# Split-precision scores for the sample queries in the stick-breaking attention

A Trainium2 kernel in Tile, reviewed for correctness before it was run.

## The reference

~~~python
import jax, jax.numpy as jnp
from jax import lax
import numpy as np
D_MODEL = 2048
BATCH = 1
SEQ = 256
DEPTH = 1
DEC_BATCH = 1
DEC_SEQ = 64
PAST_LEN = 256
CHUNK = 64
Q_BLOCK = 128
SB_HEAD_DIM = 128
SB_HEADS = D_MODEL // 256
SB_WIDTH = SB_HEADS * SB_HEAD_DIM
SGU_GROUP_DIM = 128
SGU_GROUPS = D_MODEL // 256
SGU_WIDTH = SGU_GROUPS * SGU_GROUP_DIM
SGU_LEN = 128
D_FF = -(-8 * D_MODEL // (3 * 256)) * 256
IN_COLS = 3 * SB_WIDTH + 2 * SGU_WIDTH + 2 * D_MODEL
EPS = 1e-6
kernel_name = "stickbreak_sgu_hybrid_stream_step"
def rmsnorm(x, g):
    x32 = x.astype(jnp.float32)
    y = x32 * lax.rsqrt(jnp.mean(x32 * x32, axis=-1, keepdims=True) + EPS)
    return (y * g.astype(jnp.float32)).astype(x.dtype)
def stick_breaking_block(q_blk, q_pos, k, v, k_pos):
    z = jnp.einsum('bqhd,bkhd->bhqk', q_blk.astype(jnp.float32), k.astype(jnp.float32)) * (SB_HEAD_DIM ** -0.5)
    mask = k_pos[None, :] < q_pos[:, None]
    log_beta = jax.nn.log_sigmoid(z)
    log_stay = jnp.where(mask, jax.nn.log_sigmoid(-z), 0.0)
    log_rest = lax.cumsum(log_stay, axis=3, reverse=True) - log_stay
    w = jnp.where(mask, jnp.exp(log_beta + log_rest), 0.0)
    o = jnp.einsum('bhqk,bkhd->bqhd', w, v.astype(jnp.float32))
    return o.astype(q_blk.dtype)
def stick_breaking_prompt(q, k, v):
    B, S = q.shape[0], q.shape[1]
    nb = S // Q_BLOCK
    pos = jnp.arange(S)
    qb = q.reshape(B, nb, Q_BLOCK, SB_HEADS, SB_HEAD_DIM).transpose(1, 0, 2, 3, 4)
    pb = pos.reshape(nb, Q_BLOCK)
    out = lax.map(lambda a: stick_breaking_block(a[0], a[1], k, v, pos), (qb, pb))
    return out.transpose(1, 0, 2, 3, 4).reshape(B, S, SB_HEADS, SB_HEAD_DIM)
def stick_breaking_sample(q, k_new, v_new, cache_k_l, cache_v_l):
    past = cache_k_l.shape[1]
    t = q.shape[1]
    k = jnp.concatenate([cache_k_l, k_new], axis=1)
    v = jnp.concatenate([cache_v_l, v_new], axis=1)
    return stick_breaking_block(q, past + jnp.arange(t), k, v, jnp.arange(past + t))
def spatial_gate(u, vn, w_s, b_s):
    B, T = vn.shape[0], vn.shape[1]
    L = min(T, SGU_LEN)
    nb = T // L
    c = jnp.arange(L) // CHUNK
    mask = c[None, :] <= c[:, None]
    w = jnp.where(mask, w_s[:, :L, :L], 0.0)
    vg = vn.reshape(B, nb, L, SGU_GROUPS, SGU_GROUP_DIM)
    s = jnp.einsum('gts,bnsgc->bntgc', w, vg) + b_s[:, :L].T[None, None, :, :, None]
    return u * s.reshape(B, T, SGU_WIDTH)
def layer(x, l, cache_k, cache_v, norm_mix, w_in, b_gate, sgu_norm, w_spatial, b_spatial,
          w_branch_a, w_branch_b, w_out, norm_ffn, w_gate_up, w_down):
    B, T = x.shape[0], x.shape[1]
    xn = rmsnorm(x, norm_mix[l])
    proj = xn @ w_in[l]
    q, k, v, u, vs, g = jnp.split(proj, [SB_WIDTH, 2 * SB_WIDTH, 3 * SB_WIDTH,
                                         3 * SB_WIDTH + SGU_WIDTH, 3 * SB_WIDTH + 2 * SGU_WIDTH], axis=-1)
    q = q.reshape(B, T, SB_HEADS, SB_HEAD_DIM)
    k = k.reshape(B, T, SB_HEADS, SB_HEAD_DIM)
    v = v.reshape(B, T, SB_HEADS, SB_HEAD_DIM)
    if cache_k is None:
        a = stick_breaking_prompt(q, k, v)
    else:
        a = stick_breaking_sample(q, k, v, cache_k[l], cache_v[l])
    a = a.reshape(B, T, SB_WIDTH)
    u = jax.nn.gelu(u)
    vs = rmsnorm(jax.nn.gelu(vs), sgu_norm[l])
    bb = spatial_gate(u, vs, w_spatial[l], b_spatial[l])
    gates = jax.nn.sigmoid(g + b_gate[l])
    g_a, g_b = gates[..., :D_MODEL], gates[..., D_MODEL:]
    merged = g_a * (a @ w_branch_a[l]) + g_b * (bb @ w_branch_b[l])
    h = x + merged @ w_out[l]
    hn = rmsnorm(h, norm_ffn[l])
    gu = hn @ w_gate_up[l]
    h = h + (jax.nn.silu(gu[..., :D_FF]) * gu[..., D_FF:]) @ w_down[l]
    return h, k, v, vs
def trunk(x, cache_k, cache_v, norm_mix, w_in, b_gate, sgu_norm, w_spatial, b_spatial,
          w_branch_a, w_branch_b, w_out, norm_ffn, w_gate_up, w_down, norm_final):
    ks, vs_list, svs = [], [], []
    for l in range(DEPTH):
        x, k, v, sv = layer(x, l, cache_k, cache_v, norm_mix, w_in, b_gate, sgu_norm, w_spatial,
                            b_spatial, w_branch_a, w_branch_b, w_out, norm_ffn, w_gate_up, w_down)
        ks.append(k)
        vs_list.append(v)
        svs.append(sv)
    return rmsnorm(x, norm_final), jnp.stack(ks), jnp.stack(vs_list), jnp.stack(svs)
def setup_inputs(seed: int = 0) -> dict:
    key = jax.random.key(seed)
    ks = jax.random.split(key, 20)
    f32 = jnp.float32
    n = lambda k, shape, s: (jax.random.normal(k, shape, f32) * s)
    return {
        "x_prompt": n(ks[0], (BATCH, SEQ, D_MODEL), 1.0),
        "x_sample": n(ks[1], (DEC_BATCH, DEC_SEQ, D_MODEL), 1.0),
        "cache_k": n(ks[2], (DEPTH, DEC_BATCH, PAST_LEN, SB_HEADS, SB_HEAD_DIM), 1.0),
        "cache_v": n(ks[3], (DEPTH, DEC_BATCH, PAST_LEN, SB_HEADS, SB_HEAD_DIM), 1.0),
        "norm_mix": 1.0 + n(ks[4], (DEPTH, D_MODEL), 0.02),
        "w_in": n(ks[5], (DEPTH, D_MODEL, IN_COLS), D_MODEL ** -0.5),
        "b_gate": n(ks[6], (DEPTH, 2 * D_MODEL), 0.02),
        "sgu_norm": 1.0 + n(ks[7], (DEPTH, SGU_WIDTH), 0.02),
        "w_spatial": n(ks[8], (DEPTH, SGU_GROUPS, SGU_LEN, SGU_LEN), SGU_LEN ** -0.5),
        "b_spatial": 1.0 + n(ks[9], (DEPTH, SGU_GROUPS, SGU_LEN), 0.1),
        "w_branch_a": n(ks[10], (DEPTH, SB_WIDTH, D_MODEL), SB_WIDTH ** -0.5),
        "w_branch_b": n(ks[11], (DEPTH, SGU_WIDTH, D_MODEL), SGU_WIDTH ** -0.5),
        "w_out": n(ks[12], (DEPTH, D_MODEL, D_MODEL), D_MODEL ** -0.5),
        "norm_ffn": 1.0 + n(ks[13], (DEPTH, D_MODEL), 0.02),
        "w_gate_up": n(ks[14], (DEPTH, D_MODEL, 2 * D_FF), D_MODEL ** -0.5),
        "w_down": n(ks[15], (DEPTH, D_FF, D_MODEL), D_FF ** -0.5),
        "norm_final": 1.0 + n(ks[16], (D_MODEL,), 0.02),
    }
def reference(x_prompt, x_sample, cache_k, cache_v, norm_mix, w_in, b_gate, sgu_norm, w_spatial,
              b_spatial, w_branch_a, w_branch_b, w_out, norm_ffn, w_gate_up, w_down, norm_final):
    y_prompt, k_prompt, v_prompt, _ = trunk(
        x_prompt, None, None, norm_mix, w_in, b_gate, sgu_norm, w_spatial, b_spatial,
        w_branch_a, w_branch_b, w_out, norm_ffn, w_gate_up, w_down, norm_final)
    y_sample, k_sample, v_sample, sgu_v_sample = trunk(
        x_sample, cache_k, cache_v, norm_mix, w_in, b_gate, sgu_norm, w_spatial, b_spatial,
        w_branch_a, w_branch_b, w_out, norm_ffn, w_gate_up, w_down, norm_final)
    return (y_prompt, y_sample, k_prompt, v_prompt, k_sample, v_sample, sgu_v_sample)
_drawn_inputs = setup_inputs
def setup_inputs(seed=0):
    import zlib
    import numpy as np
    out = dict(_drawn_inputs(seed))
    spreads = {}
    factors = {'norm_mix': 2.743, 'b_gate': 8.0, 'sgu_norm': 2.84, 'norm_ffn': 4.174, 'norm_final': 2.903}
    for name, (base, spread) in spreads.items():
        noise = np.random.default_rng([zlib.crc32(name.encode()), seed]).standard_normal(out[name].shape)
        drawn = base * np.exp(spread * noise) if base else spread * noise
        out[name] = __import__('jax').numpy.asarray(drawn.astype(out[name].dtype))
    for name, factor in factors.items():
        out[name] = (out[name] * factor).astype(out[name].dtype)
    return out
~~~

## The kernel before

This version passed the check below.

~~~python
from contextlib import ExitStack
import concourse.bass as bass
import concourse.tile as tile
from concourse import mybir
from concourse.masks import make_identity
from concourse._compat import with_exitstack
F32 = mybir.dt.float32
F32R = mybir.dt.float32r
AF = mybir.ActivationFunctionType
ALU = mybir.AluOpType
P = 128
TP = 256
TS = 64
T = TP + TS
D = 2048
KD = D // P
H = 8
HALF = 8
FF = 5632
KF = FF // P
SLICES = ((0, 16), (16, 16), (32, 12))
PAST = 256
EPS = 1e-6
NEG = -1.0e30
QSCALE = 128.0 ** -0.5
WARM = 10
START_BUFS = 8
@with_exitstack
def stream_step(ctx: ExitStack, tc: tile.TileContext, xT, w_in, w_a, w_b, w_out, w_gu, w_down,
                gains, ws_t, bs, ck_t, cv, y_t, k_t, v_t, sv_t):
    nc = tc.nc
    pool = lambda name, bufs=1, **kw: ctx.enter_context(tc.tile_pool(name=name, bufs=bufs, **kw))
    const = pool("const")
    wraw = pool("wraw", 3)
    wsplit = pool("wsplit", 4)
    big = pool("big")
    tmp = pool("tmp", 2)
    psum = pool("psum", space=bass.MemoryType.PSUM)
    def acc():
        return psum.tile([P, 512], F32, tag="acc", bufs=3, name="acc")
    def aux():
        return psum.tile([P, 512], F32, tag="aux", bufs=4, name="aux")
    def aux1():
        return psum.tile([P, 512], F32, tag="aux1", bufs=1, name="aux1")
    state = {"tick": 0}
    later: dict[int, list] = {}
    def at(tick, fn, *a):
        assert tick > state["tick"], (tick, state["tick"])
        later.setdefault(tick, []).append((fn, a))
    def tick():
        state["tick"] += 1
        for fn, a in later.pop(state["tick"], ()):
            fn(*a)
    def weights(src, n, view=lambda t: t):
        raw = wraw.tile([P, HALF * P], F32, tag="raw", name="raw")
        d = nc.sync.dma_start(out=view(raw[:, : n * P]), in_=src)
        if state["tick"] < 4:
            tc.keep_in_program_order(d)
        wh = wsplit.tile([P, HALF * P], F32R, tag="wh", name="wh")
        wl = wsplit.tile([P, HALF * P], F32R, tag="wl", name="wl")
        nc.scalar.copy(out=wh[:, : n * P], in_=raw[:, : n * P])
        nc.vector.tensor_tensor(out=wl[:, : n * P], in0=raw[:, : n * P],
                                in1=wh[:, : n * P].bitcast(F32), op=ALU.subtract)
        return wh, wl
    def product(ps, w, j, x, first, last):
        wh, wl = w
        a, b = wh[:, j * P : (j + 1) * P], wl[:, j * P : (j + 1) * P]
        nc.tensor.matmul(ps[:, :T], a, x[0], start=first, stop=False)
        nc.tensor.matmul(ps[:, :T], a, x[1], start=False, stop=False)
        nc.tensor.matmul(ps[:, :T], b, x[0], start=False, stop=last)
    def block(src, act):
        ps = acc()
        nk = len(act)
        for k0 in range(0, nk, HALF):
            n = min(HALF, nk - k0)
            w = weights(src[:, k0 * P : (k0 + n) * P], n)
            for j in range(n):
                product(ps, w, j, act[k0 + j], k0 + j == 0, k0 + j == nk - 1)
            tick()
        return ps[:, :T]
    def slot(tag):
        return big.tile([P, T], F32R, tag=tag, bufs=32, name=tag)
    def pair(name):
        return big.tile([P, 2 * T], F32, tag="D", bufs=8, name=name)
    def halves(n, name):
        out, both = [], []
        for i in range(n):
            if i % 2 == 0:
                t = pair(name)
                both.append(t)
            out.append(t[:, i % 2 * T : (i % 2 + 1) * T])
        return out, both
    def split(tag, src):
        hi, lo = slot(tag), slot(tag)
        nc.scalar.copy(out=hi, in_=src)
        nc.vector.tensor_tensor(out=lo, in0=src, in1=hi.bitcast(F32), op=ALU.subtract)
        return hi, lo
    def gained(tag, src, gain):
        hi, lo = slot(tag), slot(tag)
        nc.scalar.activation(out=hi, in_=src, func=AF.Copy, scale=gain)
        nc.vector.scalar_tensor_tensor(out=lo, in0=src, scalar=gain, in1=hi.bitcast(F32),
                                       op0=ALU.mult, op1=ALU.subtract)
        return hi, lo
    def t320(tag, bufs=2, dt=F32):
        return tmp.tile([P, T], dt, tag=tag, bufs=bufs, name=tag)
    const.tile([P, 32], F32, name="margin")
    ones = const.tile([P, P], F32, name="ones")
    tc.keep_in_program_order(nc.gpsimd.memset(ones, 1.0))
    gain = const.tile([P, 88], F32, name="gain")
    nc.scalar.dma_start(out=gain, in_=gains)
    g_mix, g_ffn, g_fin = gain[:, 0:16], gain[:, 16:32], gain[:, 32:48]
    g_sgu, b_gate = gain[:, 48:56], gain[:, 56:88]
    eps_t = const.tile([P, 1], F32, name="eps_t")
    nc.gpsimd.memset(eps_t, EPS)
    warm = const.tile([P, 1], F32, name="warm")
    nc.scalar.activation(out=warm, in_=eps_t, func=AF.Square)
    ident = const.tile([P, P], F32, name="ident")
    make_identity(nc, ident)
    def newton(r, ms, e):
        nc.vector.reciprocal(out=r, in_=r)
        nc.vector.scalar_tensor_tensor(out=e, in0=ms, scalar=-0.5, in1=r, op0=ALU.mult, op1=ALU.mult)
        nc.vector.tensor_tensor(out=e, in0=e, in1=r, op=ALU.mult)
        nc.vector.scalar_tensor_tensor(out=r, in0=e, scalar=1.5, in1=r, op0=ALU.add, op1=ALU.mult)
    def rms(name, totals, width):
        ps = aux1()
        for i, t in enumerate(totals):
            nc.tensor.matmul(ps[:, :T], ones.bitcast(F32R), t, start=i == 0, stop=i == len(totals) - 1)
        ms = t320("ev")
        nc.vector.tensor_scalar(out=ms, in0=ps[:, :T], scalar1=1.0 / width, scalar2=EPS,
                                op0=ALU.mult, op1=ALU.add)
        r = const.tile([P, T], F32, tag="rms", bufs=2, name=name)
        nc.scalar.activation(out=r, in_=ps[:, :T], func=AF.Sqrt, bias=eps_t, scale=1.0 / width)
        newton(r, ms, t320("bb"))
        return r
    def sum_halves(t):
        hi, lo = (const.tile([P, T], F32R, tag=n, name=n) for n in ("sumh", "suml"))
        nc.vector.tensor_copy(hi, t)
        nc.vector.tensor_tensor(out=lo, in0=t, in1=hi.bitcast(F32), op=ALU.subtract)
        return hi, lo
    class Squares:
        def __init__(self, name):
            self.total = const.tile([P, T], F32, tag="total", bufs=2, name=name)
            self.n = 0
        def add(self, src, engine=None):
            if self.n == 0:
                nc.scalar.activation(out=self.total, in_=src, func=AF.Square)
            else:
                sq = t320("sq", 1)
                nc.scalar.activation(out=sq, in_=src, func=AF.Square)
                (engine or nc.gpsimd).tensor_tensor(out=self.total, in0=self.total, in1=sq, op=ALU.add)
            self.n += 1
    w_qkv = w_in[0 : 3 * H].rearrange("(b h) p k -> b p h k", h=H)
    xs = []
    first = [[acc(), acc()], [aux(), aux()], [aux(), aux()]]
    totx = const.tile([P, T], F32, tag="total", bufs=2, name="totx")
    xp = [pair("x") for _ in range(KD // 2)]
    dummy = aux1()
    unit = nc.const_aps.tensor(1.0, [P, P], F32)
    for _ in range(WARM):
        nc.tensor.matmul(dummy[:, :P], unit, unit, start=True, stop=True)
    def load_x(c, n):
        nc.sync.dma_start(out=xp[c // 2].rearrange("p (c t) -> p c t", c=2)[:, c % 2 : c % 2 + n, :],
                          in_=xT[:, c : c + n, :])
    def load_w(b, c, n):
        raw = spool.tile([P, HALF * P], F32, tag="raw0", bufs=START_BUFS, name="raw0")
        nc.sync.dma_start(out=raw[:, : 2 * n * P].rearrange("p (h k) -> p h k", h=2),
                          in_=w_qkv[b, :, 0:2, c * P : (c + n) * P])
        return raw
    def split_w(raw, n, chunks=None):
        w = ws[-1] if chunks and chunks.start else tuple(
            wsplit.tile([P, HALF * P], F32R, tag=t, name=t) for t in ("wh", "wl"))
        r, h, l = (t[:, : 2 * n * P].rearrange("p (h k) -> p h k", h=2) for t in (raw, *w))
        if chunks:
            r, h, l = (t[:, :, chunks.start * P : chunks.stop * P] for t in (r, h, l))
        nc.scalar.copy(out=h, in_=r)
        nc.vector.tensor_tensor(out=l, in0=r, in1=h.bitcast(F32), op=ALU.subtract)
        return w
    def use_w(b, wh, wl, c, n):
        for w, parts, last in ((wh, (0, 1), False), (wl, (0,), True)):
            for j in range(n):
                for h in range(2):
                    for i in parts:
                        nc.tensor.matmul(first[b][h][:, :T], w[:, (h * n + j) * P : (h * n + j + 1) * P],
                                         xs[c + j][i], start=not last and c + j + i == 0,
                                         stop=last and c + j == KD - 1)
    def x_split(c, n):
        for m in range(c, c + n):
            xs.append(gained("A", xp[m // 2][:, m % 2 * T : (m % 2 + 1) * T], g_mix[:, m : m + 1]))
    def squares(c, n):
        for x in xp[c // 2 : (c + n) // 2]:
            if x is xp[0]:
                nc.scalar.activation(out=sqx, in_=x, func=AF.Square)
            else:
                s = spool.tile([P, 2 * T], F32, tag="xx", bufs=1, name="xx")
                nc.scalar.activation(out=s, in_=x, func=AF.Square)
                nc.vector.tensor_tensor(out=sqx, in0=sqx, in1=s, op=ALU.add)
    ENGINES = {mybir.EngineType.SP, mybir.EngineType.Activation, mybir.EngineType.DVE, mybir.EngineType.PE}
    got = {}
    STEPS = ((0, 2), (2, 2), (4, 4), (8, 4), (12, 4))
    with tc.tile_pool(name="start", bufs=1) as spool, tc.manual_schedule(engines=ENGINES):
        sqx = spool.tile([P, 2 * T], F32, name="sqx")
        load_x(0, 2)
        raws = {(0, 0): load_w(0, 0, 2)}
        for b, c in ((1, 0), (2, 0)):
            raws[b, c] = load_w(b, c, 2)
        for i, (c, n) in enumerate(STEPS[1:], 1):
            for m in range(c, c + n, 2):
                load_x(m, 2)
            if c == 8:
                load_x(12, 2)
                load_x(14, 2)
            for b in range(3):
                raws[b, c] = load_w(b, c, n)
            if c == 8:
                break
        for b in range(3):
            raws[b, 12] = load_w(b, 12, 4)
        for c, n in STEPS:
            ws = []
            if c == 0:
                x_split(0, 1)
                ws.append(split_w(raws[0, 0], n, slice(0, 1)))
                x_split(1, 1)
                split_w(raws[0, 0], n, slice(1, 2))
            else:
                x_split(c, n)
                ws.append(split_w(raws[0, c], n))
            if c == 12:
                squares(12, 4)
                nc.vector.tensor_tensor(out=totx, in0=sqx[:, :T], in1=sqx[:, T:], op=ALU.add)
                hx = sum_halves(totx)
            for b in (1, 2):
                ws.append(split_w(raws[b, c], n))
            for b in range(3):
                use_w(b, *ws[b], c, n)
                if c == 12 and b == 1:
                    got["rx"] = rms("rx", hx, D)
            if c in (2, 4, 8):
                squares(0 if c == 2 else c, 4)
    attn = {}
    att_ctx = ExitStack()
    apool = att_ctx.enter_context(tc.tile_pool(name="attn", bufs=1))
    wst = apool.tile([P, H, P], F32, name="wst")
    bsb = apool.tile([P, H, P], F32, name="bsb")
    wso = apool.tile([P, H // 2, P], F32, name="wso")
    nc.gpsimd.memset(wso, 0.0)
    def gate_load():
        tc.keep_in_program_order(nc.sync.dma_start(out=wst.rearrange("p g t -> p (g t)"), in_=ws_t))
        nc.gpsimd.memset(wst[64:128, :, 0:64], 0.0)
        by_pair = ws_t.rearrange("p (g j t) -> j p g t", j=2, t=P)
        for j in range(2):
            r = slice(j * TS, (j + 1) * TS)
            nc.gpsimd.dma_start(out=wso[r, :, r], in_=by_pair[j, 0:TS, :, 0:TS])
    def bias_load():
        tc.keep_in_program_order(
            nc.sync.dma_start(out=bsb.rearrange("p g t -> p (g t)"), in_=bs.to_broadcast([P, H * P])))
    Z, KT = 384, T + PAST
    mdiag = apool.tile([P, P], F32, name="mdiag")
    nc.gpsimd.memset(mdiag, 0.0)
    nc.gpsimd.affine_select(out=mdiag, in_=mdiag, pattern=[[-1, P]], base=0, channel_multiplier=1,
                            compare_op=ALU.is_gt, fill=NEG)
    mown = apool.tile([P, TS], F32, name="mown")
    wown = apool.tile([P, P], F32, name="wown")
    nc.gpsimd.memset(wown, 0.0)
    ROWS = (slice(0, TS), slice(TS, P))
    for r in ROWS:
        nc.gpsimd.tensor_copy(mown[r, :], mdiag[r, r])
    def att_new(p):
        attn[p] = {"q": apool.tile([P, 2, T], F32, tag="q", bufs=2, name="q"),
                   "k": apool.tile([P, 2, KT], F32, tag="k", bufs=2, name="k"),
                   "v": apool.tile([P, 2, T], F32, tag="v", bufs=2, name="v")}
    U16 = mybir.dt.uint16
    def planes(name, n):
        return pair(name)[:, 0:n].bitcast(U16).rearrange("p (w n) -> p w n", w=2)
    def apart(to, src):
        nc.scalar.copy(out=to, in_=src.bitcast(U16).rearrange("p (n w) -> p w n", w=2))
    def turn(src):
        to = planes("turned", src.shape[2])
        flat = lambda t: t.rearrange("p w n -> p (w n)")
        tc.keep_in_program_order(nc.sync.dma_start(
            out=flat(to).rearrange("p (b r) -> p b r", r=P), in_=flat(src), transpose=True))
        return to
    def together(to, src):
        nc.vector.tensor_copy(to.bitcast(U16).rearrange("p (n w) -> p w n", w=2), src)
    def att_keys(p):
        tc.keep_in_program_order(nc.sync.dma_start(
            out=attn[p]["k"][:, :, T:KT],
            in_=ck_t[:, 2 * p * PAST : (2 * p + 2) * PAST].rearrange("p (h t) -> p h t", h=2)))
    def att_rows(p):
        cvt = attn[p]["cv"] = apool.tile([P, 2, 2, P], F32, tag="cv", name="cv")
        tc.keep_in_program_order(nc.sync.dma_start(out=cvt.rearrange("p i h d -> p i (h d)"),
                                                   in_=cv[:, :, 2 * p * P : (2 * p + 2) * P]))
    def parts(src):
        n = src.free_size()
        hi, lo = (slot("B")[:, 0:n] for _ in range(2))
        view = lambda t: t.rearrange("p (j d) -> p j d", j=src.shape[1]) if len(src.shape) == 3 else t
        nc.scalar.copy(out=view(hi), in_=src)
        nc.vector.tensor_tensor(out=view(lo), in0=src, in1=view(hi.bitcast(F32)), op=ALU.subtract)
        return hi, lo
    THREE = ((0, 0), (0, 1), (1, 0))
    def att_parts(p):
        s = attn[p]
        s["qp"] = parts(s["q"][:, :, P:TP])
        s["kp"] = [parts(s["k"][:, j, 0:TP]) for j in range(2)]
    def att_scores(p):
        s = attn[p]
        q, k, qp = s["q"], s["k"], s["qp"]
        za, zs = (aux(), aux()), aux()
        for j in range(2):
            nc.tensor.matmul(za[j][:, 0:P], q[:, j, 0:P], k[:, j, 0:P], start=True, stop=True)
            for a, b in THREE:
                nc.tensor.matmul(za[j][:, P:Z], qp[a][:, j * P : (j + 1) * P], s["kp"][j][b], start=a + b == 0, stop=a == 1)
        for j, r in enumerate(ROWS):
            nc.tensor.matmul(zs[r, 0 : KT - TP], q[:, j, TP:T], k[:, j, TP:KT], start=True, stop=True)
        z = s["z"] = pair("z0"), pair("z1")[:, 0 : Z + TS]
        for j in range(2):
            diag = [t[:, 0:Z].rearrange("p (i t) -> p i t", i=3)[:, 0:3:2, :] for t in (z[j], za[j])]
            nc.vector.tensor_tensor(out=diag[0], in0=diag[1], in1=mdiag.unsqueeze(1).broadcast_to([P, 2, P]), op=ALU.add)
            nc.vector.tensor_copy(z[j][:, P : 2 * P], za[j][:, P : 2 * P])
        nc.vector.tensor_tensor(out=z[1][:, Z:], in0=zs[:, 0:TS], in1=mown, op=ALU.add)
        nc.vector.tensor_copy(z[0][:, Z:], zs[:, TS : TS + PAST])
        es = []
        for zz in z:
            e = pair("e")[:, : zz.shape[1]]
            nc.scalar.activation(out=e, in_=zz, func=AF.Abs)
            nc.scalar.activation(out=e, in_=e, func=AF.Exp, scale=-1.0)
            nc.scalar.activation(out=e, in_=e, func=AF.Ln, bias=1.0)
            nc.vector.scalar_tensor_tensor(out=e, in0=zz, scalar=0.0, in1=e, op0=ALU.max, op1=ALU.add)
            es.append(e)
        for j, lo, hi, begin in ((0, 0, P, 0.0), (0, P, Z, 0.0), (1, 0, P, 0.0), (1, P, Z, 0.0),
                                 (1, Z, Z + TS, 0.0), (0, Z, Z + PAST, es[1][:, Z : Z + 1])):
            back = es[j][:, lo:hi][:, ::-1]
            nc.vector.tensor_tensor_scan(out=back, data0=ones[:, 0:1].broadcast_to([P, hi - lo]), data1=back,
                                         initial=begin, op0=ALU.mult, op1=ALU.add)
        for zz, e in zip(z, es):
            nc.vector.tensor_tensor(out=zz, in0=zz, in1=e, op=ALU.subtract)
        nc.scalar.activation(out=z[0], in_=z[0], func=AF.Exp)
        nc.scalar.activation(out=z[1][:, 0:Z], in_=z[1][:, 0:Z], func=AF.Exp)
        for r in ROWS:
            nc.scalar.activation(out=wown[r, r], in_=z[1][r, Z:], func=AF.Exp)
        y = s["wp"] = planes("wp0", 5 * P), planes("wp1", 4 * P)
        apart(y[0], z[0])
        apart(y[1][:, :, 0:Z], z[1][:, 0:Z])
        apart(y[1][:, :, Z:], wown)
    def att_turn(p, what):
        s = attn[p]
        s[what] = [turn(t) for t in ((s["vp"],) if what == "vt" else s["wp"])]
    def att_join(p, what):
        s = attn[p]
        t = s[what]
        if what == "vt":
            av = s["av"] = apool.tile([P, 5 * P], F32, tag="av", name="av")
            together(av, t[0])
            s["ap"] = parts(av[:, 0 : 4 * P].rearrange("p (j d) -> p j d", j=2)[:, :, 0:P])
        else:
            wt = s["wt"] = apool.tile([P, 9 * P], F32, tag="wt", name="wt")
            together(wt[:, 0 : 5 * P], t[0])
            together(wt[:, 5 * P :], t[1])
            s["tp"] = [parts(wt[:, j * 5 * P : j * 5 * P + TP]) for j in range(2)]
    def att_out(p):
        s = attn.pop(p)
        wt, av, cvt = s["wt"], s["av"], s["cv"]
        po = aux1(), aux()
        mm = lambda out, a, b, first, last: nc.tensor.matmul(out, a, b, start=first, stop=last, skip_group_check=True)
        mm(po[0][:, TP : TP + P], av[:, 4 * P :], wt[:, 8 * P :], True, False)
        for j, r in enumerate(ROWS):
            for i in range(2):
                lo = Z + i * P + j * TS
                mm(po[0][:, TP + j * TS : TP + (j + 1) * TS], cvt[:, i, j, :], wt[:, lo : lo + TS], False, i == 1)
        for j in range(2):
            w = wt[:, j * 5 * P : j * 5 * P + Z]
            for a, b in THREE:
                mm(po[j][:, 0:TP], s["ap"][a][:, j * P : (j + 1) * P], s["tp"][j][b], a + b == 0, False)
            mm(po[j][:, P:TP], av[:, (2 * j + 1) * P : (2 * j + 2) * P], w[:, TP:], False, True)
        aT[2 * p] = split("B", po[0][:, 0:T])
        hi, lo = aT[2 * p + 1] = slot("B"), slot("B")
        for r, src in ((slice(0, TP), po[1][:, 0:TP]), (slice(TP, T), po[0][:, T : T + TS])):
            nc.scalar.copy(out=hi[:, r], in_=src)
            nc.vector.tensor_tensor(out=lo[:, r], in0=src, in1=hi[:, r].bitcast(F32), op=ALU.subtract)
    aT: dict[int, tuple] = {}
    def head_out(name, ps, h):
        s = attn[h // 2]
        o = s[name][:, h % 2, 0:T]
        if name == "q":
            nc.vector.scalar_tensor_tensor(out=o, in0=ps, scalar=QSCALE, in1=got["rx"],
                                           op0=ALU.mult, op1=ALU.mult)
        else:
            nc.vector.tensor_tensor(out=o, in0=ps, in1=got["rx"], op=ALU.mult)
            nc.gpsimd.dma_start(out=(k_t if name == "k" else v_t)[h], in_=o)
        if name == "v":
            j = h % 2
            if j == 0:
                s["vp"] = planes("vp", 5 * P)
            apart(s["vp"][:, :, j * TP : (j + 1) * TP], o[:, 0:TP])
            apart(s["vp"][:, :, 4 * P + j * TS : 4 * P + (j + 1) * TS], o[:, TP:T])
    def first_out():
        for name, b in (("q", 0), ("k", 1), ("v", 2)):
            for h in range(2):
                head_out(name, first[b][h][:, :T], h)
    def attend(p, now):
        at(now + 2, att_scores, p)
        at(now + 5, att_turn, p, "vt")
        at(now + 11, att_rows, p)
        at(now + 8, att_join, p, "vt")
        at(now + 12, att_turn, p, "wt")
        at(now + 14, att_join, p, "wt")
        at(now + 16, att_out, p)
    att_new(0)
    at(state["tick"] + 1, first_out)
    at(state["tick"] + 2, att_parts, 0)
    at(state["tick"] + 2, att_keys, 0)
    attend(0, state["tick"] + 2)
    at(state["tick"] + 14, gate_load)
    at(state["tick"] + 16, bias_load)
    for h in range(2, H):
        if h % 2 == 0:
            att_new(h // 2)
            at(state["tick"] + 11, att_keys, h // 2)
        for name, b in (("k", 1), ("q", 0), ("v", 2)):
            head_out(name, block(w_in[b * H + h], xs), h)
        if h % 2:
            att_parts(h // 2)
            attend(h // 2, state["tick"])
    sq = Squares("sq_v")
    vs, _ = halves(H, "vs")
    for g in range(H):
        ps = block(w_in[4 * H + g], xs)
        t = t320("ev")
        nc.vector.tensor_tensor(out=t, in0=ps, in1=got["rx"], op=ALU.mult)
        nc.scalar.activation(out=vs[g], in_=t, func=AF.Gelu_apprx_tanh)
        sq.add(vs[g])
    hv = sum_halves(sq.total)
    us, _ = halves(H, "us")
    bT: dict[int, tuple] = {}
    vplane, vturned, vnat = {}, {}, {}
    def sgu_norm():
        got["rv"] = rms("rv", hv, H * P)
    def sgu_gain(p):
        own = apool.tile([P, 2, T], F32, tag="q", bufs=2, name="vown")[:, 0, 0:P]
        for j in range(2):
            g = 2 * p + j
            for out, r in ((vs[g][:, 0:TP], slice(0, TP)), (own[:, j * TS : (j + 1) * TS], slice(TP, T))):
                nc.vector.scalar_tensor_tensor(out=out, in0=vs[g][:, r], scalar=g_sgu[:, g : g + 1],
                                               in1=got["rv"][:, r], op0=ALU.mult, op1=ALU.mult)
            nc.gpsimd.dma_start(out=sv_t[g], in_=own[:, j * TS : (j + 1) * TS])
        y = vplane[p] = planes("vsp", 5 * P)
        for j in range(2):
            apart(y[:, :, j * TP : (j + 1) * TP], vs[2 * p + j][:, 0:TP])
        apart(y[:, :, 4 * P :], own)
    def sgu_turn(p):
        vturned[p] = turn(vplane.pop(p))
    def sgu_join(p):
        t = apool.tile([P, 5 * P], F32, tag="av", name="vsn") if p % 2 else apool.tile([P, 9 * P], F32, tag="wt", name="vsn")
        together(t[:, 0 : 5 * P], vturned.pop(p))
        vnat[p] = t[:, 0 : 5 * P].rearrange("p (i d) -> p i d", i=5)
    def sgu_mix(p):
        vn = vnat.pop(p)
        pg = [aux(), aux()]
        nc.tensor.matmul(pg[0][:, 256:384], vn[:, 4], wso[:, p], start=True, stop=True)
        for i in range(4):
            nc.tensor.matmul(pg[i // 2][:, i % 2 * P : (i % 2 + 1) * P], vn[:, i], wst[:, 2 * p + i // 2, :],
                             start=True, stop=True)
        for j in range(2):
            g = 2 * p + j
            b = t320("bb")
            nc.vector.tensor_tensor(out=b[:, 0:TP].rearrange("p (i t) -> p i t", i=2),
                                    in0=pg[j][:, 0:TP].rearrange("p (i t) -> p i t", i=2),
                                    in1=bsb[:, g : g + 1, :].broadcast_to([P, 2, P]), op=ALU.add)
            nc.vector.tensor_tensor(out=b[:, TP:T], in0=pg[0][:, TP + j * TS : TP + (j + 1) * TS],
                                    in1=bsb[:, g, 0:TS], op=ALU.add)
            nc.vector.tensor_tensor(out=b, in0=b, in1=us[g], op=ALU.mult)
            bT[g] = split("B", b)
    base = state["tick"]
    at(base + 1, sgu_norm)
    for p, mix in enumerate((9, 11, 14, 18)):
        at(base + 1 + 3 * p, sgu_gain, p)
        at(base + 6 + 3 * p, sgu_turn, p)
        at(base + (8, 10, 13, 16)[p], sgu_join, p)
        at(base + mix, sgu_mix, p)
    for g in range(H):
        ps = block(w_in[3 * H + g], xs)
        t = t320("ev")
        nc.vector.tensor_tensor(out=t, in0=ps, in1=got["rx"], op=ALU.mult)
        nc.scalar.activation(out=us[g], in_=t, func=AF.Gelu_apprx_tanh)
    mctx = ExitStack()
    merged = []
    for m in range(KD):
        gate = []
        for i in range(2):
            ps = block(w_in[5 * H + i * KD + m], xs)
            t = t320("ev")
            nc.vector.tensor_tensor(out=t, in0=ps, in1=got["rx"], op=ALU.mult)
            gt = t320(f"gate{i}", 1)
            nc.scalar.activation(out=gt, in_=t, func=AF.Sigmoid, bias=b_gate[:, i * KD + m : i * KD + m + 1])
            gate.append(gt)
        if m == 0:
            att_ctx.close()
            mpool = mctx.enter_context(tc.tile_pool(name="merged", bufs=1))
        ps = block(w_a[m], [aT[h] for h in range(H)])
        t = t320("mg", 1)
        nc.vector.tensor_tensor(out=t, in0=ps, in1=gate[0], op=ALU.mult)
        ps = block(w_b[m], [bT[g] for g in range(H)])
        nc.vector.tensor_tensor(out=gate[1], in0=ps, in1=gate[1], op=ALU.mult)
        nc.vector.tensor_tensor(out=t, in0=t, in1=gate[1], op=ALU.add)
        hi = mpool.tile([P, T], F32R, tag="C", bufs=32, name="mh")
        lo = mpool.tile([P, T], F32R, tag="C", bufs=32, name="ml")
        nc.scalar.copy(out=hi, in_=t)
        nc.vector.tensor_tensor(out=lo, in0=t, in1=hi.bitcast(F32), op=ALU.subtract)
        merged.append((hi, lo))
    (hs, ypair), hg = halves(KD, "h"), []
    sq = Squares("sq_h")
    for m in range(KD):
        x = t320("xr")
        tc.keep_in_program_order(nc.sync.dma_start(out=x, in_=xT[:, m, :]))
        ps = block(w_out[m], merged)
        nc.vector.tensor_tensor(out=hs[m], in0=ps, in1=x, op=ALU.add)
        hg.append(gained("A", hs[m], g_ffn[:, m : m + 1]))
        sq.add(hs[m], nc.vector if m == KD - 1 else None)
    hh = sum_halves(sq.total)
    mctx.close()
    at(state["tick"] + 2, lambda: got.update(rh=rms("rh", hh, D)))
    sqf = Squares("sq_f")
    last = const.tile([P, T], F32, name="last")
    mhalf = const.tile([P, 3], F32, name="mhalf")
    nc.gpsimd.memset(mhalf, -0.5)
    PIECES = (slice(P, T), slice(0, P))
    keep = tc.keep_in_program_order
    def busy(n):
        d = aux()
        for _ in range(n):
            keep(nc.tensor.matmul(d[:, 0:P], ones, hs[0][:, 0:P], start=True, stop=True))
    for s0, n in SLICES:
        act = []
        pend = []
        def finish(pg, pu):
            t = t320("ev")
            nc.vector.tensor_tensor(out=t, in0=pg, in1=got["rh"], op=ALU.mult)
            nc.scalar.activation(out=t, in_=t, func=AF.Silu)
            u = t320("bb")
            nc.vector.tensor_tensor(out=u, in0=pu, in1=got["rh"], op=ALU.mult)
            nc.vector.tensor_tensor(out=u, in0=u, in1=t, op=ALU.mult)
            act.append(split("B", u))
        for j in range(s0, s0 + n):
            pg = block(w_gu[j], hg)
            pu = block(w_gu[KF + j], hg)
            finish(pg, pu)
        for m in range(KD):
            ps = block(w_down[m][:, s0 * P : (s0 + n) * P], act)
            if s0 + n == KF and m == KD - 1:
                for r in PIECES:
                    keep(nc.vector.tensor_tensor(out=hs[m][:, r], in0=ps[:, r], in1=hs[m][:, r], op=ALU.add))
                    nc.scalar.activation(out=last[:, r], in_=hs[m][:, r], func=AF.Square)
            else:
                nc.vector.tensor_tensor(out=hs[m], in0=ps, in1=hs[m], op=ALU.add)
            if s0 + n < KF:
                continue
            if m < KD - 1:
                sqf.add(hs[m], nc.vector)
            keep(nc.vector.tensor_scalar(out=hs[m], in0=hs[m], scalar1=g_fin[:, m : m + 1], scalar2=None,
                                         op0=ALU.mult))
    spans = ((192, slice(2, 3)), (128, slice(1, 2)), (0, slice(0, 1)))
    ps = aux1()
    for i, t in enumerate((sqf.total, last)):
        for t0, c in spans:
            keep(nc.tensor.matmul(ps[:, c], t[:, t0 : t0 + P], ones[:, 0:1], start=i == 0 and t0 == 192, stop=i == 1,
                                  skip_group_check=True))
        if i == 0:
            busy(1)
    ms, r = (const.tile([P, 3], F32, name=f"col{i}") for i in range(2))
    nc.vector.tensor_scalar(out=ms, in0=ps[:, 0:3], scalar1=1.0 / D, scalar2=EPS, op0=ALU.mult, op1=ALU.add)
    nc.gpsimd.tensor_tensor(out=r, in0=ms, in1=mhalf, op=ALU.pow)
    busy(4)
    rf = aux()
    for t0, c in spans:
        keep(nc.tensor.matmul(rf[:, t0 : t0 + P], r[:, c].to_broadcast([P, P]), ident, start=True, stop=True))
    for i in range(KD):
        nc.vector.tensor_tensor(out=hs[i], in0=hs[i], in1=rf[:, :T], op=ALU.mult)
    done = 0
    for n in (1, 1, 2, 2, 2, 2, 2, 2, 1, 1):
        y = ypair[done // 2].rearrange("p (c t) -> p c t", c=2)[:, done % 2 : done % 2 + n, :]
        nc.sync.dma_start(out=y_t[:, done : done + n, :], in_=y)
        done += n
def _blocks(w):
    k, c = w.shape
    return w.reshape(k // P, P, c // P, P).transpose(2, 1, 0, 3).reshape(c // P, P, k)
def _columns(v):
    return v.reshape(-1, P).T
def kernel(**inputs):
    import numpy as np
    import concourse.bacc as bacc
    from concourse.bass_utils import run_bass_kernel_spmd
    a = {k: np.asarray(v) for k, v in inputs.items()}
    x = np.concatenate([a["x_prompt"][0], a["x_sample"][0]], axis=0)
    arrays = {
        "xT": x.T.reshape(KD, P, T).transpose(1, 0, 2),
        "w_in": _blocks(a["w_in"][0]),
        "w_a": _blocks(a["w_branch_a"][0]),
        "w_b": _blocks(a["w_branch_b"][0]),
        "w_out": _blocks(a["w_out"][0]),
        "w_gu": _blocks(a["w_gate_up"][0]),
        "w_down": _blocks(a["w_down"][0]),
        "gains": np.concatenate([_columns(a[n].reshape(-1)) for n in
                                 ("norm_mix", "norm_ffn", "norm_final", "sgu_norm", "b_gate")], axis=1),
        "ws_t": a["w_spatial"][0].transpose(2, 0, 1).reshape(P, H * P),
        "bs": a["b_spatial"][0].reshape(1, H * P),
        "ck_t": a["cache_k"][0, 0].transpose(2, 1, 0).reshape(P, H * PAST),
        "cv": a["cache_v"][0, 0].reshape(2, P, H * P).transpose(1, 0, 2),
    }
    arrays = {n: np.ascontiguousarray(v) for n, v in arrays.items()}
    outs = {"y_t": (P, KD, T), "k_t": (H, P, T), "v_t": (H, P, T), "sv_t": (H, P, TS)}
    nc = bacc.Bacc("TRN2", target_bir_lowering=False, num_devices=1)
    args = [nc.dram_tensor(n, v.shape, F32, kind="ExternalInput").ap() for n, v in arrays.items()]
    args += [nc.dram_tensor(n, s, F32, kind="ExternalOutput").ap() for n, s in outs.items()]
    with tile.TileContext(nc) as tc:
        stream_step(tc, *args)
    r = run_bass_kernel_spmd(nc, [arrays], core_ids=[0]).results[0]
    def rows(t):
        return np.ascontiguousarray(t.transpose(2, 0, 1))
    y, k, v, sv = rows(r["y_t"].transpose(1, 0, 2)), rows(r["k_t"]), rows(r["v_t"]), rows(r["sv_t"])
    return (
        y[:TP].reshape(1, TP, D), y[TP:].reshape(1, TS, D),
        k[:TP].reshape(1, 1, TP, H, P), v[:TP].reshape(1, 1, TP, H, P),
        k[TP:].reshape(1, 1, TS, H, P), v[TP:].reshape(1, 1, TS, H, P),
        sv.reshape(1, 1, TS, H * P),
    )
~~~

## The change

The scores of the 64 sample queries against their own and cached keys were plain fp32 matmuls; the change computes them from float32r high and low parts, as the second prompt block already does. The high and low parts of each head's 64 queries are packed side by side into one 128-column stationary operand, so two matmuls per head, one for each part of the keys, give all four partial products. The two 64-row halves of the result are then added: ScalarE moves the opposite half into `low`, and VectorE adds it while writing `z`. The aim is fewer TensorE passes at about fp32 accuracy.

~~~diff
--- before.py
+++ after.py
@@ -301,25 +301,37 @@
     def att_parts(p):
         s = attn[p]
         s["qp"] = parts(s["q"][:, :, P:TP])
         s["kp"] = [parts(s["k"][:, j, 0:TP]) for j in range(2)]
+        own = s["qs"] = slot("B")[:, 0 : 4 * TS].rearrange("p (j w t) -> p j w t", j=2, w=2)
+        new = s["q"][:, :, TP:T]
+        nc.scalar.copy(out=own[:, :, 0], in_=new)
+        nc.vector.tensor_tensor(out=own[:, :, 1], in0=new, in1=own[:, :, 0].bitcast(F32), op=ALU.subtract)
+        s["ks"] = [parts(s["k"][:, j, TP:KT]) for j in range(2)]
     def att_scores(p):
         s = attn[p]
         q, k, qp = s["q"], s["k"], s["qp"]
-        za, zs = (aux(), aux()), aux()
+        za, zs = (aux(), aux()), (aux(), aux())
         for j in range(2):
             nc.tensor.matmul(za[j][:, 0:P], q[:, j, 0:P], k[:, j, 0:P], start=True, stop=True)
             for a, b in THREE:
                 nc.tensor.matmul(za[j][:, P:Z], qp[a][:, j * P : (j + 1) * P], s["kp"][j][b], start=a + b == 0, stop=a == 1)
-        for j, r in enumerate(ROWS):
-            nc.tensor.matmul(zs[r, 0 : KT - TP], q[:, j, TP:T], k[:, j, TP:KT], start=True, stop=True)
+        for j in range(2):
+            for b in range(2):
+                nc.tensor.matmul(zs[j][:, 0 : KT - TP], s["qs"][:, j].rearrange("p w t -> p (w t)"), s["ks"][j][b],
+                                 start=b == 0, stop=b == 1)
         z = s["z"] = pair("z0"), pair("z1")[:, 0 : Z + TS]
         for j in range(2):
             diag = [t[:, 0:Z].rearrange("p (i t) -> p i t", i=3)[:, 0:3:2, :] for t in (z[j], za[j])]
             nc.vector.tensor_tensor(out=diag[0], in0=diag[1], in1=mdiag.unsqueeze(1).broadcast_to([P, 2, P]), op=ALU.add)
             nc.vector.tensor_copy(z[j][:, P : 2 * P], za[j][:, P : 2 * P])
-        nc.vector.tensor_tensor(out=z[1][:, Z:], in0=zs[:, 0:TS], in1=mown, op=ALU.add)
-        nc.vector.tensor_copy(z[0][:, Z:], zs[:, TS : TS + PAST])
+        low = t320("low", 1)
+        for j, r in enumerate(ROWS):
+            nc.scalar.copy(out=low[r, :], in_=zs[j][ROWS[1 - j], 0:T])
+        for j, r in enumerate(ROWS):
+            nc.vector.tensor_tensor(out=z[0][r, Z:], in0=zs[j][r, TS : TS + PAST], in1=low[r, TS:], op=ALU.add)
+            nc.vector.tensor_tensor(out=z[1][r, Z:], in0=zs[j][r, 0:TS], in1=low[r, 0:TS], op=ALU.add)
+        nc.vector.tensor_tensor(out=z[1][:, Z:], in0=z[1][:, Z:], in1=mown, op=ALU.add)
         es = []
         for zz in z:
             e = pair("e")[:, : zz.shape[1]]
             nc.scalar.activation(out=e, in_=zz, func=AF.Abs)
~~~

## The check

The check is the build for the chip, then a run in the instruction-level simulator with its race detector on. The run must end, and the outputs must be finite and agree with the reference within bounds. The ways it can end:

A. it passes
B. a data race: two accesses to the same memory (SBUF, PSUM or DRAM) that nothing orders, a PSUM bank conflict among them
C. a semaphore race: a wait that different increments can meet, or an increment or clear that is not ordered with a wait and can change what the wait sees
D. deadlock or hang: instructions wait on each other for ever, whether the build finds the cycle, the simulator stops, or the run times out
E. NaN or inf turns up in an output or on the way
F. wrong values: finite, but they differ from the reference by more than the check allows
G. a read of memory that was never written or still holds another tile's data, or an access out of bounds
H. the build refuses the kernel: no space, an operand or instruction that the hardware rules do not allow, or a check of the builder such as low-precision accumulation
I. the chip stops the program with an error

## The review, before the run

**SBUF space (least trusted).** `low = t320("low", 1)` adds a new tag to `tmp`, which stays open for the whole kernel. Bytes per partition:
- `const`: 10624. This is margin 128, ones 512, gain 352, ident 512, rms 2560, sumh/suml 2560, total 2560, last 1280, and five small tiles padded to 32 each.
- `wraw`: 3 × 4096 = 12288. `wsplit`: 8 × 4096 = 32768.
- `big`: A 40960, B 40960, D 20480, together 102400.
- `tmp` before: ev 2560, bb 2560, sq 1280, gate0/gate1 2560, mg 1280, xr 2560, together 12800. It is now 14080.

The base grows from 170880 to 172160. Above it sits one of three pools in turn: `start` (37888), `attn` (40192) or `merged` (32 × 1280 = 40960).

The peak with `merged` was 211840 and is now 213120. The Trainium skill's SBUF page gives 224 KiB active less 16 KiB of descriptor scratch, which is 212992. The new peak is 128 bytes over, before counting whatever `nc.const_aps` occupies. Leaving the small tiles unpadded saves only 116 bytes. It fits only if the never-written `margin` is not charged, or if late `const` tiles such as `last` are not reserved while `merged` is open. In `apool`, the same tile would have peaked at 212352.

**Cached keys of pair 0.** `att_parts` now reads `s["k"][:, j, TP:KT]`, columns 256 to 575. `first_out` at tick 1 writes only columns 0 to 319. Columns 320 to 575 come from `att_keys`. The schedule queues `at(state["tick"] + 2, att_parts, 0)` and then `at(state["tick"] + 2, att_keys, 0)`, and `tick()` runs them in that order.

The split is therefore traced before the DMA, so Tile orders the DMA after the read instead of before it. The `k` tile lies where the closed `start` pool kept `raw0`, so the read meets stale bytes. This is a certain second fault if the build gets through. Pairs 1 to 3 are safe: `att_keys` fires 11 ticks after `att_new`, and `att_parts` runs after 12.

**B slots (32).** `att_parts` now takes 11: qp 2, kp 4, qs 1, ks 4. At pair 3 (tick 36) the live slots are aT 8, the `ap` of pair 2 with 2, and these 11, making 21. At tick 52, during `att_out(3)`, there are 12 + 6 + 4 = 22. The bT tiles start at tick 61 and fill the tag to exactly 32 with aT. There is no slot deadlock.

**PSUM.** acc 3, aux 4 and aux1 1 make eight banks. `att_scores` holds four aux tiles at once and aux has four. The tiles of `first` are drained at tick 1, and `att_out` and `sgu_mix` come later in order. Each zs group is `start=b == 0, stop=b == 1` in its own bank over all 128 rows and 320 columns. Tile orders the ScalarE and VectorE reads of one bank.

**Shapes and layout.** `own` is 4 × 64 = 256 columns of a 320-column slot. `parts` of the keys uses exactly 320. The stationary operand is [128, 128], with columns 0–63 the high part and 64–127 the low part. For j=0 the sum lands on rows 0–63, for j=1 on rows 64–127, matching `ROWS`, `mown` and `wown`. The ScalarE copy shifts by 64 partitions between aligned starts. Each VectorE add of the two halves has one PSUM and one SBUF input on the same rows.

**Numerics.** All four partial products are summed, which is at least as complete as `THREE`. The mask is added after the sum.

**Semaphores.** All are generated by Tile, and no manual one is added.

Chances: A 4%, B 1%, C 1%, D 2%, E 3%, F 1%, G 32%, H 55%, I 1%.
Forecast: H.

## The result

The version was refused by the build.

~~~text
ValueError: Not enough space for pool "merged" with 40 kb per partition, max_allocated=0 in MemoryType.SB. There was 39.71875 kb per partition left
  Pool allocated at kernel.py:510
  line 627, in kernel: stream_step(tc, *args)
~~~

## The repair

A later version passed the same check. Against the failing version:

~~~diff
--- before.py
+++ after.py
@@ -306,6 +306,8 @@
         new = s["q"][:, :, TP:T]
         nc.scalar.copy(out=own[:, :, 0], in_=new)
         nc.vector.tensor_tensor(out=own[:, :, 1], in0=new, in1=own[:, :, 0].bitcast(F32), op=ALU.subtract)
+    def att_past(p):
+        s = attn[p]
         s["ks"] = [parts(s["k"][:, j, TP:KT]) for j in range(2)]
     def att_scores(p):
         s = attn[p]
@@ -324,7 +326,7 @@
             diag = [t[:, 0:Z].rearrange("p (i t) -> p i t", i=3)[:, 0:3:2, :] for t in (z[j], za[j])]
             nc.vector.tensor_tensor(out=diag[0], in0=diag[1], in1=mdiag.unsqueeze(1).broadcast_to([P, 2, P]), op=ALU.add)
             nc.vector.tensor_copy(z[j][:, P : 2 * P], za[j][:, P : 2 * P])
-        low = t320("low", 1)
+        low = t320("mg", 1)
         for j, r in enumerate(ROWS):
             nc.scalar.copy(out=low[r, :], in_=zs[j][ROWS[1 - j], 0:T])
         for j, r in enumerate(ROWS):
@@ -410,6 +412,7 @@
             for h in range(2):
                 head_out(name, first[b][h][:, :T], h)
     def attend(p, now):
+        at(now + 1, att_past, p)
         at(now + 2, att_scores, p)
         at(now + 5, att_turn, p, "vt")
         at(now + 11, att_rows, p)
@@ -419,8 +422,8 @@
         at(now + 16, att_out, p)
     att_new(0)
     at(state["tick"] + 1, first_out)
+    at(state["tick"] + 1, att_keys, 0)
     at(state["tick"] + 2, att_parts, 0)
-    at(state["tick"] + 2, att_keys, 0)
     attend(0, state["tick"] + 2)
     at(state["tick"] + 14, gate_load)
     at(state["tick"] + 16, bias_load)
~~~

## Which parts matter

Each of these was run through the same check:

- only the part of the repair at lines 327 to 327 (from `low = t320("low", 1)`) of the failing version: read memory that it had not written, or went out of bounds ("RuntimeError: Attempt to read data for sbuf tensor k_630 (id: 117) accessed memory that's potentially conflicting with /   - raw0_153 (line 165, id: 34)")
- only the part of the repair at lines 422 to 423 (from `at(state["tick"] + 2, att_parts, 0)`) of the failing version: was refused by the build, as before
- the repair without its part at lines 327 to 327 (from `low = t320("low", 1)`) of the failing version: was refused by the build, as before
- the repair without its part at lines 422 to 423 (from `at(state["tick"] + 2, att_parts, 0)`) of the failing version: passed the check

## Why

**The fault.** The line `low = t320("low", 1)` in `att_scores` brings a new tag into the `tmp` pool. That pool is opened at the top of `stream_step` and stays open to the end. A tag holds its slots for the life of its pool, so the scratch tile costs its space everywhere, not only during the attention.

One `low` slot is T = 320 fp32 values, 1280 bytes or 1.25 KiB per partition.

The pool that no longer fits is `merged`. Its two allocation lines share tag "C" with `bufs=32` and a [P, T] tile: 32 × 1280 = 40960 bytes, the "40 kb per partition" of the message. The message gives 39.71875 kb left, which is 40672 bytes. The shortfall is 288 bytes.

Without `low`, 39.71875 + 1.25 = 40.96875 KiB would have been left. `merged` would then have fitted with 992 bytes to spare. That agrees with the passing earlier version, though no tool printed the 992.

The message is about `merged` although the tile is used in the attention. The `attn` pool sums to 40192 bytes (39.25 KiB), which still fits in what was left. `merged` opens after `att_ctx.close()` and needs 768 bytes more.

**What the repair does about it.** `low = t320("mg", 1)` reuses a tag that `tmp` already has, with the same shape and the same single buffer, so the pool does not grow. The other user of "mg" is the merge loop, written later in the code. Tile hands the slot over once the earlier tile is released. This cures the shortage. The repair without this line was refused as before, so the repair needs the line.

**A second fault behind the first.** This line alone does not give a pass. That run stopped with a read of `k_630` over bytes of `raw0_153`.

The failing version put the split of the cached keys, `s["ks"] = [parts(s["k"][:, j, TP:KT]) for j in range(2)]`, into `att_parts`. For pair 0, `att_parts` and `att_keys` are both registered at `state["tick"] + 2`, with `att_parts` first, and `tick()` runs them in that order. The split of columns 320 to 575 is therefore issued before the DMA that fills them. The tile's memory had held `raw0` from the closed `start` pool. Tile can make a later write wait for an earlier read, but it cannot move the read behind a write that comes after it in the code.

The repair changes this in two places:
- It moves the split into `att_past`, registered by `attend` at `now + 1`. For pair 0 that is `state["tick"] + 3`, after `att_keys` even at its old tick.
- It moves `att_keys` for pair 0 to `state["tick"] + 1`.

The repair without the second move passed, so that move is not needed once `att_past` exists. The move by itself was refused by the build as before, since it frees no space. None of the scheduling lines has anything to do with the refusal.

**What is not settled.** The renamed tag plus the earlier `att_keys`, without `att_past`, would put the DMA before the split in code order; not run. The messages do not itemise the space below `merged`, so which padding or constants make up the exact 39.71875 kb stays open.

## On a chip

The space fault never reaches a chip, because the build refuses the kernel; the limit behind it is real memory, since the Trainium skill's SBUF page gives about 208 KiB usable per partition on trn2 after the descriptor scratch. The key split hidden behind it would do harm: by the code, the score matmuls of the 64 sample queries in heads 0 and 1 would use parts made from leftover `raw0` bytes, which would give wrong values (not run on a chip).

## The review in hindsight

The review named the cause and the letter. The deciding step was to treat `low = t320("low", 1)` as a tag in a pool that "stays open for the whole kernel", to add up every pool together with the largest one that sits on top, and to compare the sum with the limit. It found a former peak of 211840 against 212992. That leaves 1152 bytes for a tag of 1280, and it picked out `merged` rather than `attn` as the pool that overflows.

Its excess was slightly low. It put the excess at 128 bytes, where the message gives 288. The review had left `nc.const_aps` uncounted and said so; whether that accounts for the other 160 bytes is not shown.

The second suspicion was also right, in mechanism and in the tile it named. The run with only the tag renamed stopped on a read of `k` over `raw0`, as predicted from the order of the two `at(state["tick"] + 2, ...)` lines.

One real flaw lies in the chances. The review calls the stale read "a certain second fault if the build gets through", which leaves almost no room for a pass, yet A was given 4%.

## What to carry to other kernels

When a change adds a tag to a pool that lives for the whole kernel, add its bytes to the peak of every phase, not only the phase that uses it; here 1.25 KiB of attention scratch pushed out a pool opened later. A scratch tile can often share an existing tag of the same shape whose other uses come at another time, which costs no space. When a new read of a tile is put into a function called by a schedule, check that the load of those very columns is registered to run earlier, the order of entries at the same tick included. A build refusal can hide a second fault, so keep reading past the first one.
